# A change to a kernel

A Trainium2 kernel in Tile for eight cores. Each change is traced through the code before it is run; then its result is given, and at the end why.

## The inputs

From the reference program:

~~~python
D_MODEL = 1024
BATCH = 1
SEQ = 1024
DEPTH = 1
CHUNK = 64
N_META = 16
Q_BLOCK = 128
SB_HEADS = 8
SB_HEAD_DIM = 64
SB_WIDTH = SB_HEADS * SB_HEAD_DIM
SB_SCALE = SB_HEAD_DIM ** -0.5
HG_HEADS = 4
HG_KEY_DIM = 128
HG_VAL_DIM = 128
HG_KEY_WIDTH = HG_HEADS * HG_KEY_DIM
HG_VAL_WIDTH = HG_HEADS * HG_VAL_DIM
HG_SCALE = HG_KEY_DIM ** -0.5
N_BRANCH = 2
SPLIT_SIZES = (SB_WIDTH, SB_WIDTH, SB_WIDTH, SB_WIDTH,
               HG_KEY_WIDTH, HG_KEY_WIDTH, HG_VAL_WIDTH, HG_VAL_WIDTH,
               D_MODEL, D_MODEL)
IN_COLS = sum(SPLIT_SIZES)
EPS = 1e-6
kernel_name = "hybrid_stickbreak_hgrn2_block"
_drawn_inputs = setup_float32
def setup_float32(seed: int = 0) -> dict:
    key = jax.random.key(0)
    ks = jax.random.split(key, 10)
    f32 = jnp.float32
    x = jax.random.normal(ks[0], (BATCH, SEQ, D_MODEL), f32)
    meta = jax.random.normal(ks[1], (N_META, D_MODEL), f32)
    norm_g = 1.0 + 0.02 * jax.random.normal(ks[2], (DEPTH, D_MODEL), f32)
    w_in = jax.random.normal(ks[3], (DEPTH, D_MODEL, IN_COLS), f32) * D_MODEL ** -0.5
    w_sb_out = jax.random.normal(ks[4], (DEPTH, SB_WIDTH, D_MODEL), f32) * SB_WIDTH ** -0.5
    w_hg_out = jax.random.normal(ks[5], (DEPTH, HG_VAL_WIDTH, D_MODEL), f32) * HG_VAL_WIDTH ** -0.5
    w_out = jax.random.normal(ks[6], (DEPTH, D_MODEL, D_MODEL), f32) * D_MODEL ** -0.5
    hg_norm_g = 1.0 + 0.02 * jax.random.normal(ks[7], (DEPTH, HG_VAL_WIDTH), f32)
    hg_lb_logits = 0.1 * jax.random.normal(ks[8], (DEPTH + 1, HG_KEY_WIDTH), f32)
    final_norm_g = 1.0 + 0.02 * jax.random.normal(ks[9], (D_MODEL,), f32)
    return {"x": x, "meta": meta, "norm_g": norm_g, "w_in": w_in, "w_sb_out": w_sb_out,
            "w_hg_out": w_hg_out, "w_out": w_out, "hg_norm_g": hg_norm_g,
            "hg_lb_logits": hg_lb_logits, "final_norm_g": final_norm_g}
def setup_float32(seed=0):
    import zlib
    import numpy as np
    out = dict(_drawn_inputs(seed))
    spreads = {}
    factors = {'meta': 4.542,
     'norm_g': 5.076,
     'hg_norm_g': 8.0,
     'hg_lb_logits': 8.0,
     'final_norm_g': 2.851}
    for name, (base, spread) in spreads.items():
        noise = np.random.default_rng([zlib.crc32(name.encode()), seed]).standard_normal(out[name].shape)
        drawn = base * np.exp(spread * noise) if base else spread * noise
        out[name] = __import__('jax').numpy.asarray(drawn.astype(out[name].dtype))
    for name, factor in factors.items():
        out[name] = (out[name] * factor).astype(out[name].dtype)
    return out
def setup_inputs():
    return {k: jnp.asarray(v).astype(jnp.bfloat16) for k, v in setup_float32(0).items()}
~~~

## The kernel

This version passes the check below.

~~~python
from contextlib import ExitStack
import ml_dtypes
import numpy as np
import concourse.bass as bass
import concourse.tile as tile
from concourse import mybir
from concourse.replica_groups import get_cc_xor_peer_info
F32 = mybir.dt.float32
BF = mybir.dt.bfloat16
I32 = mybir.dt.int32
AF = mybir.ActivationFunctionType
OP = mybir.AluOpType
GROUPS = [list(range(8))]
EPS = 1e-6
NEG = -30000.0
LEVELS = (1, 2, 4, 8, 16)
def input_shard_spec():
    return {
        "hg_norm_g": (None, ("core_a", "core_b")),
        "hg_lb_logits": (None, ("core_a", "core_b")),
    }
def _const_block():
    p = np.arange(128)[:, None]
    c = np.arange(128)[None, :]
    ident = (p == c).astype(np.float32)
    negtri = -(p > c).astype(np.float32)
    negones = -np.ones((128, 128), np.float32)
    maskneg = np.where(p >= c, NEG, 0.0).astype(np.float32)
    q = p % 32
    t = np.arange(32)[None, :]
    ms = [(q == t)]
    for B in LEVELS:
        ms.append((q // (2 * B) == t // (2 * B)) & (q % (2 * B) < B) & (t % (2 * B) >= B))
    return np.concatenate([ident, -ident, negtri, negones, maskneg] + [m.astype(np.float32) for m in ms], axis=1)
def kernel(tc: tile.TileContext, ins: dict, outs: list) -> None:
    nc = tc.nc
    x, meta, w_in = ins["x"], ins["meta"], ins["w_in"]
    out = outs[0]
    consts_d = nc.inline_tensor(_const_block().astype(ml_dtypes.bfloat16), name="cblk")
    fl_np = np.zeros((8, 2), np.float32)
    fl_np[0::2, 0] = 1.0
    fl_np[1::2, 1] = 1.0
    flags_d = nc.inline_tensor(fl_np, name="cflags")
    with ExitStack() as es:
        es.enter_context(tc.manual_schedule(engines={mybir.EngineType.SP, mybir.EngineType.Activation, mybir.EngineType.PE, mybir.EngineType.DVE, mybir.EngineType.Pool}))
        pid = nc.sync.partition_id()
        hg, half = pid // 2, pid % 2
        pid_v = nc.vector.partition_id()
        half_v = pid_v % 2
        cp = es.enter_context(tc.sbuf_pool(name="cp", bufs=1))
        wp = es.enter_context(tc.sbuf_pool(name="wp", bufs=1))
        big = es.enter_context(tc.sbuf_pool(name="big", bufs=1))
        xp = es.enter_context(tc.sbuf_pool(name="xp", bufs=3))
        sm = es.enter_context(tc.sbuf_pool(name="sm", bufs=4))
        wk = es.enter_context(tc.sbuf_pool(name="wk", bufs=3))
        pp = es.enter_context(tc.psum_pool(name="pp", bufs=1))
        def mm_tile(name):
            return pp.tile([128, 512], F32, name=name, tag="mm", bufs=4)
        uAB = big.tile([128, 16, 512], BF, name="uAB", tag="u16")
        uA, uB = uAB[:, 0:8, :], uAB[:, 8:16, :]
        pair = es.enter_context(ExitStack())
        srecv = big.tile([128, 8, 128], BF, name="srecv")
        cx = pair.enter_context(tc.collective(replica_groups=GROUPS, shared_outs=[uB, srecv[:]], sems=2))
        xsem, ssem = cx.sems
        cst = cp.tile([128, 640 + 192], BF, name="cst")
        ident = cst[:, 0:128]
        negident = cst[:, 128:256]
        negtri = cst[:, 256:384]
        negones = cst[:, 384:512]
        maskneg = cst[:, 512:640]
        gT = cp.tile([128, 8], BF, name="gT")
        def load_cols(dst, start, n):
            nc.sync.dma_start(out=dst, in_=w_in[0, :, bass.ds(start, n)].rearrange("(k p) c -> p k c", p=128))
        xt = [None] * 9
        def load_x(i):
            t = xp.tile([128, 1024], BF, name="xt", tag="xt", bufs=10)
            if i == 4:
                nc.sync.dma_start(out=t[0:16, :], in_=meta[:, :])
            else:
                nc.sync.dma_start(out=t[:], in_=x[0, bass.ds(half * 512 + 128 * i, 128), :])
            xt[i] = t
        wf = wp.tile([128, 8, 128], BF, name="wf", tag="wf")
        wq = wp.tile([128, 8, 128], BF, name="wq", tag="wq")
        wig = wp.tile([128, 8, 256], BF, name="wig", tag="wig")
        wqk = wp.tile([128, 8, 128], BF, name="wqk", tag="wqk")
        wgv = wp.tile([128, 8, 128], BF, name="wgv", tag="wgv")
        load_x(0)
        load_x(1)
        load_x(4)
        nc.scalar.dma_start(out=cst[:], in_=consts_d[:, :])
        nc.scalar.dma_start(out=gT[:], in_=ins["norm_g"][0, :].rearrange("(k p) -> p k", p=128))
        pid_a = nc.scalar.partition_id()
        half_a = pid_a % 2
        load_x(2)
        load_x(3)
        load_cols(wq[:], hg * 128 + 2048, 128)
        lbl = cp.tile([128, 2], BF, name="lbl")
        nc.sync.dma_start(out=lbl[:], in_=ins["hg_lb_logits"].rearrange("a k -> k a"))
        gv = cp.tile([128, 128], BF, name="gv")
        nc.sync.dma_start(out=gv[:], in_=ins["hg_norm_g"][0:1, :].broadcast_to([128, 128]))
        load_cols(wf[:], hg * 128 + 2560, 128)
        load_cols(wig[:, :, 0:128], hg * 128 + 3072, 128)
        load_cols(wig[:, :, 128:256], hg * 128 + 3584, 128)
        load_cols(wqk[:, :, 0:64], pid * 64, 64)
        load_cols(wqk[:, :, 64:128], pid * 64 + 512, 64)
        load_cols(wgv[:, :, 0:64], pid * 64 + 1536, 64)
        load_cols(wgv[:, :, 64:128], pid * 64 + 1024, 64)
        flg = cp.tile([128, 2], F32, name="flg")
        nc.sync.dma_start(out=flg[:], in_=flags_d[bass.ds(pid, 1), :].broadcast_to([128, 2]))
        wgs = []
        def load_gate(k):
            nc.sync.dma_start(out=wgs[k][:], in_=w_in[0, :, 4096 + 512 * k:4608 + 512 * k].rearrange("(k p) c -> p k c", p=128))
        for k in range(4):
            wgs.append(wp.tile([128, 8, 512], BF, name="wg", tag="wg", bufs=4))
        wso = wp.tile([128, 4, 1024], BF, name="wso")
        who = wp.tile([128, 4, 1024], BF, name="who")
        def rsqrt_newton(name, x, w):
            z = sm.tile([128, w], F32, name="z" + name, tag="z" + name, bufs=1)
            t = sm.tile([128, w], F32, name="t" + name, tag="t" + name, bufs=1)
            nc.vector.tensor_scalar(out=z[:].bitcast(I32), in0=x.bitcast(I32), scalar1=-0.5, scalar2=1597463007.0, op0=OP.mult, op1=OP.add)
            for k in range(2):
                nc.vector.scalar_tensor_tensor(out=t[:], in0=z[:], scalar=1.0 if k == 0 else 0.25, in1=z[:], op0=OP.mult, op1=OP.mult)
                nc.vector.tensor_tensor(out=t[:], in0=t[:], in1=x, op=OP.mult)
                nc.vector.scalar_tensor_tensor(out=z[:], in0=t[:], scalar=3.0, in1=z[:], op0=OP.subtract, op1=OP.mult)
            return z
        warm = wk.tile([128, 512], BF, name="warm", tag="W", bufs=4)
        nc.vector.memset(warm[:], 0.0)
        epst = cp.tile([128, 1], F32, name="epst")
        nc.vector.memset(epst[:], EPS)
        nc.scalar.preload_act_table_set("natural_log_exp_and_others")
        Sf = big.tile([128, 528], F32, name="Sf")
        nc.vector.memset(Sf[:], 1.0)
        AT = big.tile([128, 4, 128], BF, name="AT")
        nc.vector.memset(AT[:], 0.0)
        qT = big.tile([128, 1040], BF, name="qT")
        kT = big.tile([128, 1040], BF, name="kT")
        vn = big.tile([128, 9, 128], BF, name="vn")
        for t in (qT, kT):
            nc.vector.memset(t[64:128, :].bitcast(F32), 0.0)
        nc.vector.memset(vn[:].bitcast(F32), 0.0)
        qb = {}
        kb = {}
        for B in (0,) + LEVELS + (32, 64):
            qb[B] = big.tile([128, 512], BF, name=f"qb{B}", tag=f"qb{B}")
            kb[B] = big.tile([128, 512], BF, name=f"kb{B}", tag=f"kb{B}")
            if B in LEVELS:
                nc.gpsimd.memset(qb[B][:], 0.0)
                nc.gpsimd.memset(kb[B][:], 0.0)
        gfull = cp.tile([128, 8, 128], BF, name="gfull")
        nc.gpsimd.tensor_copy(out=gfull[:], in_=gT[:].unsqueeze(2).broadcast_to([128, 8, 128]))
        lbd = cp.tile([128, 1], F32, name="lbd")
        nc.gpsimd.tensor_tensor(out=lbd[:], in0=lbl[:, 0:1], in1=lbl[:, 1:2], op=OP.subtract)
        uM = big.tile([128, 8, 16], BF, name="uM")
        rows = [128, 128, 128, 128, 16]
        xst, ptt = {}, {}
        ssb = sm.tile([128, 9], F32, name="ssb", tag="ssb", bufs=1)
        lnb = sm.tile([128, 9], F32, name="lnb", tag="lnb", bufs=1)
        rsb = sm.tile([128, 9], F32, name="rsb", tag="rsb", bufs=1)
        nc.vector.memset(ssb[:, 4:5], 1.0)
        def sumsq(i):
            n = rows[i]
            if i == 1:
                junk = wk.tile([128, 1024], BF, name="junkv", tag="tmp", bufs=3)
                nc.vector.scalar_tensor_tensor(out=junk[0:n, :], in0=xt[i][0:n, :], scalar=1.0 / 1024, in1=xt[i][0:n, :], op0=OP.mult, op1=OP.mult, accum_out=ssb[0:n, i:i + 1])
            else:
                junk = wk.tile([128, 1024], BF, name="junk", tag="junk", bufs=1)
                nc.scalar.activation(out=junk[0:n, :], in_=xt[i][0:n, :], func=AF.Square, scale=1.0 / 32, accum_out=ssb[0:n, i:i + 1])
        def rstd(a, b):
            nc.scalar.activation(out=lnb[:, a:b], in_=ssb[:, a:b], func=AF.Ln, bias=epst[:])
            nc.scalar.activation(out=rsb[:, a:b], in_=lnb[:, a:b], func=AF.Exp, scale=-0.5)
        def scale(i):
            n = rows[i]
            xst[i] = xp.tile([128, 1024], BF, name="xs", tag="xs", bufs=3)
            nc.vector.tensor_scalar(out=xst[i][0:n, :], in0=xt[i][0:n, :], scalar1=rsb[0:n, i:i + 1], scalar2=None, op0=OP.mult)
        def transp(i):
            n = rows[i]
            ptt[i] = pp.tile([128, 8, 128], BF, name="ptr", tag="ptr", bufs=2)
            for k in range(8):
                nc.tensor.transpose(ptt[i][:, k, 0:n], xst[i][0:n, 128 * k:128 * k + 128], ident[0:n, 0:n])
        def evac(i):
            n = rows[i]
            if i == 4:
                dst = uM[:]
            else:
                dst = uA[:, :, 128 * i:128 * i + 128]
            nc.vector.tensor_tensor(out=dst, in0=ptt[i][:, :, 0:n], in1=gfull[:, :, 0:n], op=OP.mult)
        pw = mm_tile("pw")
        def warm_up(k):
            for _ in range(k):
                nc.tensor.matmul(pw[:], warm[:, 0:128], warm[:], start=True, stop=True)
        warm_up(11)
        def proj(ps, w, u, n):
            for k in range(8):
                nc.tensor.matmul(ps, w[:, k, :], u[:, k, 0:n], start=(k == 0), stop=(k == 7))
        sumsq(0)
        rstd(0, 1)
        sumsq(1)
        rstd(1, 2)
        sumsq(2)
        rstd(2, 3)
        sumsq(3)
        rstd(3, 4)
        sumsq(4)
        rstd(4, 5)
        scale(0)
        transp(0)
        warm_up(2)
        scale(1)
        transp(1)
        warm_up(2)
        evac(0)
        scale(2)
        transp(2)
        warm_up(2)
        evac(1)
        scale(3)
        transp(3)
        evac(2)
        evac(3)
        scale(4)
        thl = cp.tile([128, 1], F32, name="thl")
        nc.scalar.activation(out=thl[:], in_=lbd[:], func=AF.Tanh, scale=0.5)
        psq = mm_tile("psq")
        proj(psq[:, 0:256], wq, uA, 256)
        for k in range(8):
            nc.tensor.matmul(psq[:, 256:512], wq[:, k, :], uA[:, k, 256:512], start=(k == 0), stop=(k == 7))
        transp(4)
        evac(4)
        c0 = cp.tile([128, 1], F32, name="c0")
        nc.vector.tensor_scalar(out=c0[:], in0=thl[:], scalar1=0.25, scalar2=0.75, op0=OP.mult, op1=OP.add)
        c1 = cp.tile([128, 1], F32, name="c1")
        nc.vector.tensor_scalar(out=c1[:], in0=thl[:], scalar1=-0.25, scalar2=0.25, op0=OP.mult, op1=OP.add)
        nc1 = cp.tile([128, 1], F32, name="nc1")
        nc.vector.tensor_scalar(out=nc1[:], in0=thl[:], scalar1=0.25, scalar2=-0.25, op0=OP.mult, op1=OP.add)
        for arm in tc.SwitchCoreId([mybir.EngineType.Pool], n=128):
            to = get_cc_xor_peer_info(arm.logical, 1, node_id_4=arm.node_id_4)
            cx.remote_dma(uB, uA, remote_sem=xsem, pid=to.peer_pid, routing_id=to.peer_routing_id, dma_engine_mask=to.peer_dma_mask)
        gvs = cp.tile([128, 128], BF, name="gvs")
        nc.gpsimd.tensor_scalar(out=gvs[:], in0=gv[:], scalar1=0.5 ** 5 * 128.0 ** -0.5, scalar2=None, op0=OP.mult)
        def pair_done():
            cx.wait_inc(xsem, 16, acquire=[uB])
        sig = big.tile([128, 528], F32, name="sig", tag="sig")
        qf = big.tile([128, 512], F32, name="qf")
        sq = wk.tile([128, 512], F32, name="sq", tag="tmp", bufs=3)
        nc.scalar.activation(out=sq[:], in_=psq[:], func=AF.Tanh, scale=0.5)
        nc.vector.scalar_tensor_tensor(out=qf[:], in0=sq[:], scalar=1.0, in1=psq[:], op0=OP.add, op1=OP.mult)
        for k in range(4):
            nc.vector.tensor_copy(out=wgs[k][:, 0, 0:1], in_=qf[:, 0:1])
            load_gate(k)
        psf = mm_tile("psf")
        proj(psf[:], wf, uA, 512)
        psm = mm_tile("psm")
        proj(psm[:, 0:16], wf, uM, 16)
        nc.scalar.activation(out=sig[:, 16:528], in_=psf[:], func=AF.Tanh, scale=0.5)
        nc.scalar.activation(out=sig[:, 0:16], in_=psm[:, 0:16], func=AF.Tanh, scale=0.5)
        f = big.tile([128, 528], F32, name="f")
        kk = big.tile([128, 528], F32, name="kk")
        nc.scalar.activation(out=kk[:], in_=sig[:], func=AF.Identity, scale=nc1[:], bias=c1[:])
        nc.vector.tensor_scalar(out=f[:], in0=sig[:], scalar1=c1[:], scalar2=c0[:], op0=OP.mult, op1=OP.add)
        nc.gpsimd.tensor_scalar(out=kk[:, 0:16], in0=kk[:, 0:16], scalar1=flg[:, 0:1], scalar2=None, op0=OP.mult)
        def level(B):
            a = 0 if B <= 8 else 16
            na = (528 - a) // (2 * B)
            def v(t, off):
                return t[:, off:].rearrange("p (n h b) -> p n h b", h=2, b=B)
            nc.gpsimd.tensor_tensor(out=v(qb[B], 0)[:, :, 1, :], in0=v(qf, 0)[:, :, 1, :], in1=v(f, 16)[:, :, 1, :], op=OP.mult)
            if B == 1:
                nc.vector.tensor_copy(out=v(kb[B], 0)[:, :, 0, :], in_=v(kk, 16)[:, :, 0, :])
            else:
                nc.vector.tensor_tensor(out=v(kb[B], 0)[:, :, 0, :], in0=v(kk, 16)[:, :, 0, :], in1=v(Sf, 16)[:, :, 0, :], op=OP.mult)
            Sv, Pv = v(Sf, a), v(f, a)
            sh = [128, na, B]
            if B == 1:
                nc.vector.tensor_copy(out=Sv[:, :, 0, :], in_=Pv[:, :, 1, :])
            else:
                nc.vector.tensor_tensor(out=Sv[:, :, 0, :], in0=Sv[:, :, 0, :], in1=Pv[:, :, 1, B - 1:B].broadcast_to(sh), op=OP.mult)
            nc.vector.tensor_tensor(out=Pv[:, :, 1, :], in0=Pv[:, :, 1, :], in1=Pv[:, :, 0, B - 1:B].broadcast_to(sh), op=OP.mult)
        inat = big.tile([128, 5, 128], BF, name="inat")
        gn = big.tile([128, 4, 128], BF, name="gn")
        sgvs = []
        def ig_pair(c2):
            ps = mm_tile("psi")
            for c in range(2):
                o = 256 * c2 + 128 * c
                for k in range(8):
                    nc.tensor.matmul(ps[:, 256 * c:256 * c + 256], uA[:, k, o:o + 128], wig[:, k, :], start=(k == 0), stop=(k == 7))
            pv = ps[:].rearrange("p (c w v) -> p c w v", c=2, w=2)
            sgg = wk.tile([128, 256], F32, name="sgg", tag="sgg", bufs=2)
            sgv = sgg[:].rearrange("p (c v) -> p c v", c=2)
            nc.scalar.activation(out=sgv, in_=pv[:, :, 1, :], func=AF.Tanh, scale=0.5)
            nc.scalar.activation(out=inat[:, 1 + 2 * c2:3 + 2 * c2, :], in_=pv[:, :, 0, :], func=AF.Copy)
            sgvs.append((sgv, pv))
        def ig_gate(c2):
            sgv, pv = sgvs[c2]
            nc.vector.scalar_tensor_tensor(out=sgv, in0=sgv, scalar=1.0, in1=pv[:, :, 1, :], op0=OP.add, op1=OP.mult)
        def ig_gn(c2):
            nc.gpsimd.tensor_tensor(out=gn[:, 2 * c2:2 * c2 + 2, :], in0=sgvs[c2][0], in1=gvs[:].unsqueeze(1).broadcast_to([128, 2, 128]), op=OP.mult)
        level(1)
        level(2)
        uO = big.tile([128, 8, 128], BF, name="uO")
        ig_pair(0)
        ig_gate(0)
        level(4)
        ig_pair(1)
        psm = mm_tile("psm")
        for k in range(8):
            nc.tensor.matmul(psm[0:16, 0:128], uM[:, k, :], wig[:, k, 0:128], start=(k == 0), stop=(k == 7))
        nc.scalar.activation(out=inat[0:16, 0, :], in_=psm[0:16, 0:128], func=AF.Copy)
        pair_done()
        ig_gate(1)
        level(8)
        nc.vector.tensor_copy(out=uO[:, :, bass.ds(half_v * 64, 64)], in_=uA[:, :, bass.ds(pid_v * 64, 64)])
        nc.vector.tensor_copy(out=uO[:, :, bass.ds(64 - half_v * 64, 64)], in_=uB[:, :, bass.ds(pid_v * 64, 64)])
        level(16)
        vT = big.tile([64, 1040], BF, name="vT", tag="vT")
        sgT = big.tile([64, 1040], BF, name="sgT")
        sgd = {}
        def sb_qk(u, fa):
            ps = mm_tile("ps")
            proj(ps[:], wqk, u, 512)
            nc.scalar.activation(out=qT[0:64, bass.ds(fa * 512 + 16, 512)], in_=ps[0:64, :], func=AF.Copy, scale=0.125)
            nc.scalar.activation(out=kT[0:64, bass.ds(fa * 512 + 16, 512)], in_=ps[64:128, :], func=AF.Copy)
        def sb_gv(u, fa, fv, middle=None):
            ps = mm_tile("ps")
            for k in range(8):
                if k == 4 and middle:
                    middle()
                nc.tensor.matmul(ps[:], wgv[:, k, :], u[:, k, :], start=(k == 0), stop=(k == 7))
            sgm = wk.tile([64, 512], F32, name="sgm", tag="tmp", bufs=3)
            nc.scalar.activation(out=sgm[:], in_=ps[0:64, :], func=AF.Tanh, scale=0.5)
            nc.scalar.activation(out=vT[:, bass.ds(fa * 512 + 16, 512)], in_=ps[64:128, :], func=AF.Copy, scale=0.25)
            return lambda: nc.vector.scalar_tensor_tensor(out=sgT[:, bass.ds(fv * 512 + 16, 512)], in0=sgm[:], scalar=1.0, in1=ps[0:64, :], op0=OP.add, op1=OP.mult)
        sb_qk(uA, half_a)
        level(32)
        fin = sb_gv(uA, half_a, half_v)
        level(64)
        kS = big.tile([128, 528], BF, name="kS")
        nc.vector.tensor_tensor(out=kS[:], in0=kk[:], in1=Sf[:], op=OP.mult)
        Pf = f
        fin()
        qP = big.tile([128, 512], BF, name="qP")
        nc.gpsimd.tensor_tensor(out=qP[:], in0=qf[:], in1=Pf[:, 16:528], op=OP.mult)
        nc.gpsimd.tensor_copy(out=qb[0][:], in_=qf[:])
        nc.gpsimd.tensor_copy(out=kb[0][:], in_=kk[:, 16:528])
        ig_gn(0)
        ig_gn(1)
        sb_qk(uB, 1 - half_a)
        def hg_tile(name):
            return pp.tile([128, 512], F32, name=name, tag="hg", bufs=1)
        kSn = big.tile([128, 5, 128], BF, name="kSn")
        ptk = pp.tile([128, 8, 128], BF, name="ptb", tag="hg", bufs=1)
        def kS_transposes():
            nc.tensor.transpose(ptk[0:16, 0, :], kS[:, 0:16], ident)
            for c in range(4):
                nc.tensor.transpose(ptk[:, 1 + c, :], kS[:, 16 + 128 * c:144 + 128 * c], ident)
        fin = sb_gv(uB, 1 - half_a, 1 - half_v, kS_transposes)
        nc.vector.tensor_copy(out=kSn[0:16, 0, :], in_=ptk[0:16, 0, :])
        nc.vector.tensor_copy(out=kSn[:, 1:5, :], in_=ptk[:, 1:5, :])
        pS = hg_tile("pS")
        nc.tensor.matmul(pS[:, 0:128], kSn[0:16, 0, :], inat[0:16, 0, :], start=True, stop=True)
        pD = pp.tile([128, 512], F32, name="pD", tag="pav", bufs=1)
        for c in range(4):
            nc.tensor.matmul(pD[:, 128 * c:128 * c + 128], kSn[:, 1 + c, :], inat[:, 1 + c, :], start=True, stop=True)
        S1 = big.tile([128, 128], F32, name="S1")
        send = big.tile([128, 128], BF, name="send")
        nc.vector.tensor_copy(out=S1[:], in_=pS[:, 0:128])
        cur = S1
        for c in range(4):
            last = 16 + 128 * c + 127
            nx = send if c == 3 else wk.tile([128, 128], F32, name="Sl", tag="Sl", bufs=2)
            nc.vector.scalar_tensor_tensor(out=nx[:], in0=cur[:], scalar=Pf[:, last:last + 1], in1=pD[:, 128 * c:128 * c + 128], op0=OP.mult, op1=OP.add)
            cur = nx
        inc = cx.remote_dma_broadcast_einops(srecv[:], send[:], remote_sem=ssem, repeat="R p f -> S p R f")
        fin()
        D = big.tile([128, 512], F32, name="D")
        nc.vector.tensor_copy(out=D[:], in_=pD[:])
        wo = wp.tile([128, 8, 1024], BF, name="wo")
        for t in (who, wso, wo):
            nc.vector.tensor_copy(out=t[:, 0, 0:1], in_=D[:, 0:1])
        nc.sync.dma_start(out=who[:], in_=ins["w_hg_out"][0].rearrange("(r p) c -> p r c", p=128))
        nc.sync.dma_start(out=wso[:], in_=ins["w_sb_out"][0].rearrange("(r p) c -> p r c", p=128))
        nc.sync.dma_start(out=wo[:], in_=ins["w_out"][0].rearrange("(r p) c -> p r c", p=128))
        gfin = cp.tile([128, 1024], BF, name="gfin")
        nc.sync.dma_start(out=gfin[:], in_=ins["final_norm_g"][:].unsqueeze(0).broadcast_to([128, 1024]))
        xown = big.tile([128, 1024], BF, name="xown")
        for g in range(2):
            nc.sync.dma_start(out=xown[64 * g:64 * g + 64, :], in_=x[0, bass.ds(pid * 64 + 512 * g, 64), :])
        sgate = big.tile([128, 16, 128], BF, name="sgate")
        gate_ps = {}
        def gate_mm(c4, lo=0, hi=4):
            if lo == 0:
                gate_ps[c4] = pp.tile([128, 512], F32, name="gps", tag="ptr", bufs=2)
            for c in range(lo, hi):
                for k in range(8):
                    nc.tensor.matmul(gate_ps[c4][:, 128 * c:128 * c + 128], wgs[c4][:, k, 128 * c:128 * c + 128], uO[:, k, :], start=(k == 0), stop=(k == 7))
        def gate_act(c4):
            nc.scalar.activation(out=sgate[:, 4 * c4:4 * c4 + 4, :], in_=gate_ps[c4][:].rearrange("p (c t) -> p c t", t=128), func=AF.Tanh, scale=0.5)
        a2 = None
        def intra(b0, lv):
            nonlocal a2
            pa = hg_tile("pa") if b0 == 0 else pp.tile([128, 512], F32, name="pa2", tag="pav", bufs=1)
            for bi, B in enumerate(lv):
                for c in range(4):
                    for j in range(4):
                        o = 128 * c + 32 * j
                        nc.tensor.matmul(pa[32 * j:32 * j + 32, 128 * bi + 32 * c:128 * bi + 32 * c + 32], kb[B][:, o:o + 32], qb[B][:, o:o + 32], start=True, stop=True, tile_position=(0, 32 * j))
            nl = len(lv)
            am = wk.tile([128, 4, 4, 32], F32, name="am", tag="tmp", bufs=3)
            mk = cst[:, 640 + 32 * b0:640 + 32 * (b0 + nl)].rearrange("p (l t) -> p l t", t=32).unsqueeze(2).broadcast_to([128, nl, 4, 32])
            nc.vector.tensor_tensor(out=am[:, 0:nl, :, :], in0=pa[:, 0:128 * nl].rearrange("p (l c t) -> p l c t", l=nl, t=32), in1=mk, op=OP.mult)
            if b0 == 0:
                a2 = wk.tile([128, 2, 4, 32], F32, name="a2", tag="sgg", bufs=2)
                nc.gpsimd.tensor_tensor(out=a2[:], in0=am[:, 0:2, :, :], in1=am[:, 2:4, :, :], op=OP.add)
            else:
                nc.gpsimd.tensor_tensor(out=a2[:], in0=a2[:], in1=am[:, 0:2, :, :], op=OP.add)
        def intra_fin():
            for j in range(4):
                sl = slice(32 * j, 32 * j + 32)
                nc.gpsimd.tensor_tensor(out=AT[sl, :, sl], in0=a2[sl, 0, :, :], in1=a2[sl, 1, :, :], op=OP.add)
        def intra_big():
            pa = hg_tile("pa")
            for c in range(4):
                for j in (0, 2):
                    o = 128 * c + 32 * j
                    nc.tensor.matmul(pa[32 * j:32 * j + 32, 32 * c:32 * c + 32], kb[32][:, o:o + 32], qb[32][:, o + 32:o + 64], start=True, stop=True, tile_position=(0, 32 * j))
            for c in range(4):
                o = 128 * c
                nc.tensor.matmul(pa[0:64, 128 + 64 * c:192 + 64 * c], kb[64][:, o:o + 64], qb[64][:, o + 64:o + 128], start=True, stop=True)
            for j in (0, 2):
                nc.vector.tensor_copy(out=AT[32 * j:32 * j + 32, :, 32 * j + 32:32 * j + 64], in_=pa[32 * j:32 * j + 32, 0:128].rearrange("p (c t) -> p c t", t=32))
            nc.vector.tensor_copy(out=AT[0:64, :, 64:128], in_=pa[0:64, 128:384].rearrange("p (c t) -> p c t", t=64))
        LS = {}
        AC = {}
        slots = []
        spare = [(big, "sig"), (wp, "wf"), (wp, "wqk"), (wp, "wgv"), (wp, "wig"), (big, "vT"), (xp, "xs"), (xp, "xs"), (xp, "xs")]
        def half_slot():
            if not slots:
                if spare:
                    pool, tag = spare.pop()
                    pair = pool.tile([128, 1024], BF, name="S" + tag, tag=tag, bufs=3 if tag == "xs" else 1)
                else:
                    pair = xp.tile([128, 1024], BF, name="S", tag="xt", bufs=10)
                slots.extend([pair[:, 512:1024], pair[:, 0:512]])
            return slots.pop()
        Zp = {}
        def scores(g, j):
            t0 = max(16 + 512 * g, 128 * j)
            t1 = 528 + 512 * g
            n = 128 if j < 8 else 16
            ps = mm_tile("pz")
            d1 = min(t1, 128 * j + 128)
            diag = d1 > t0
            nc.tensor.matmul(ps[0:n, 0:t1 - t0], kT[:, 128 * j:128 * j + n], qT[:, t0:t1], start=True, stop=not diag)
            if diag:
                nc.tensor.matmul(ps[0:n, 0:d1 - t0], ident[0:n, 0:n], maskneg[0:n, t0 - 128 * j:d1 - 128 * j], start=False, stop=True)
            Zp[g, j] = (ps, diag, t0, t1 - t0, n)
        def soft(g, j):
            ps, diag, t0, w, n = Zp[g, j]
            S, L = half_slot(), half_slot()
            if g == 0 or diag:
                nc.scalar.activation(out=S[0:n, 0:w], in_=ps[0:n, 0:w], func=AF.Softplus)
                nc.scalar.activation(out=L[0:n, 0:w], in_=ps[0:n, 0:w], func=AF.Softplus, scale=-1.0)
            else:
                spf = wk.tile([128, 512], F32, name="spf", tag="tmp", bufs=3)
                nc.scalar.activation(out=spf[0:n, 0:w], in_=ps[0:n, 0:w], func=AF.Softplus)
                nc.vector.tensor_tensor(out=L[0:n, 0:w], in0=spf[0:n, 0:w], in1=ps[0:n, 0:w], op=OP.subtract)
                nc.gpsimd.tensor_copy(out=S[0:n, 0:w], in_=spf[0:n, 0:w])
            LS[g, j] = (S, L, t0, w, n)
        def accum(g, j):
            S1_, _, u0, uw, un = LS[g, j + 1]
            if (g, j + 1) in AC:
                a = half_slot()
                pa_, pu0, puw = AC[g, j + 1]
                if pu0 > u0:
                    nc.vector.tensor_copy(out=a[:, 0:pu0 - u0], in_=S1_[:, 0:pu0 - u0])
                nc.vector.tensor_tensor(out=a[:, pu0 - u0:uw], in0=S1_[:, pu0 - u0:uw], in1=pa_[:, 0:puw], op=OP.add)
                AC[g, j] = (a, u0, uw)
            elif un < 128:
                a = xp.tile([128, 16], BF, name=f"ac{g}_{j}", tag=f"ac{g}_{j}", bufs=1)
                nc.vector.memset(a[:], 0.0)
                nc.vector.tensor_copy(out=a[0:un, 0:uw], in_=S1_[0:un, 0:uw])
                AC[g, j] = (a, u0, uw)
            else:
                AC[g, j] = (S1_, u0, uw)
        psm = mm_tile("psm")
        proj(psm[:, 0:16], wqk, uM, 16)
        proj(psm[:, 16:32], wgv, uM, 16)
        nc.scalar.activation(out=kT[0:64, 0:16], in_=psm[64:128, 0:16], func=AF.Copy)
        nc.scalar.activation(out=vT[:, 0:16], in_=psm[64:128, 16:32], func=AF.Copy, scale=0.25)
        scores(1, 3)
        scores(1, 2)
        gate_mm(0)
        scores(1, 1)
        scores(1, 0)
        ptv = pp.tile([128, 9, 64], BF, name="ptv", tag="hg", bufs=1)
        for j in range(9):
            n = 128 if j < 8 else 16
            nc.tensor.transpose(ptv[0:n, j, :], vT[:, 128 * j:128 * j + n], ident[0:64, 0:64])
        for j in (3, 2, 1, 0):
            soft(1, j)
        nc.scalar.activation(out=vn[:, 0:8, 0:64], in_=ptv[:, 0:8, :], func=AF.Copy)
        nc.scalar.activation(out=vn[0:16, 8, 0:64], in_=ptv[0:16, 8, :], func=AF.Copy)
        cx.wait_inc(ssem, inc, acquire=[srecv[:]])
        pair.close()
        intra(0, (0, 1, 2, 4))
        intra(4, (8, 16))
        intra_fin()
        def score(g, j):
            scores(g, j)
            soft(g, j)
        Sc = []
        def hg_state():
            cur = big.tile([128, 128], F32, name="Sin")
            nc.vector.scalar_tensor_tensor(out=cur[:].unsqueeze(1), in0=srecv[:, bass.ds(pid_v // 2 * 2, 1), :], scalar=flg[:, 1:2], in1=S1[:].unsqueeze(1), op0=OP.mult, op1=OP.add)
            for c in range(4):
                sb_ = wk.tile([128, 128], BF, name="Sb", tag="Sb", bufs=4)
                nc.vector.tensor_copy(out=sb_[:], in_=cur[:])
                Sc.append(sb_)
                if c < 3:
                    last = 16 + 128 * c + 127
                    nx = wk.tile([128, 128], F32, name="Sl2", tag="Sl2", bufs=2)
                    nc.vector.scalar_tensor_tensor(out=nx[:], in0=cur[:], scalar=Pf[:, last:last + 1], in1=D[:, 128 * c:128 * c + 128], op0=OP.mult, op1=OP.add)
                    cur = nx
        def hg_out_mm():
            po = hg_tile("po")
            for c in range(4):
                nc.tensor.matmul(po[:, 128 * c:128 * c + 128], AT[:, c, :], inat[:, 1 + c, :], start=True, stop=False)
                nc.tensor.matmul(po[:, 128 * c:128 * c + 128], qP[:, 128 * c:128 * c + 128], Sc[c][:], start=False, stop=True)
            return po
        yhT = big.tile([128, 512], BF, name="yhT", tag="kb1")
        yh = big.tile([128, 4, 128], BF, name="yh", tag="qb1")
        hss = sm.tile([128, 4], F32, name="hss", tag="hss", bufs=1)
        def hg_square(po):
            for c in range(4):
                junk = wk.tile([128, 1024], BF, name="junk", tag="junk", bufs=1)
                nc.scalar.activation(out=junk[:, 0:128], in_=po[:, 128 * c:128 * c + 128], func=AF.Square, scale=0.5 / 128.0, accum_out=hss[:, c:c + 1])
        def hg_norm(po):
            nc.vector.tensor_scalar(out=hss[:], in0=hss[:], scalar1=EPS, scalar2=None, op0=OP.add)
            hsd = rsqrt_newton("h", hss[:], 4)
            for c in range(4):
                nc.vector.scalar_tensor_tensor(out=yh[:, c, :], in0=po[:, 128 * c:128 * c + 128], scalar=hsd[:, c:c + 1], in1=gn[:, c, :], op0=OP.mult, op1=OP.mult)
        def hg_transpose():
            ptr = pp.tile([128, 8, 128], BF, name="ptb", tag="hg", bufs=1)
            for c in range(4):
                nc.tensor.transpose(ptr[:, c, :], yh[:, c, :], ident)
            nc.vector.tensor_copy(out=yhT[:], in_=ptr[:, 0:4, :].rearrange("p c t -> p (c t)"))
        for j in (8, 7, 6, 5):
            score(1, j)
            accum(1, j - 1)
        intra_big()
        gate_mm(1, 0, 1)
        score(1, 4)
        accum(1, 3)
        hg_state()
        gate_mm(1, 1, 2)
        score(0, 4)
        accum(0, 3)
        accum(1, 2)
        score(0, 3)
        accum(0, 2)
        accum(1, 1)
        gate_mm(1, 2, 3)
        score(0, 2)
        accum(0, 1)
        accum(1, 0)
        po = hg_out_mm()
        gate_mm(1, 3, 4)
        score(0, 1)
        accum(0, 0)
        hg_square(po)
        score(0, 0)
        gate_act(0)
        hg_norm(po)
        every = big.tile([128, 8, 1024], BF, name="every", tag="u16")
        nc.gpsimd.memset(every[:].bitcast(F32), 0.0)
        ysT = wp.tile([64, 8, 2, 64], BF, name="ysT", tag="wq")
        Wt = {}
        def weights(g, j):
            S, L, t0, w, n = LS[g, j]
            pe = mm_tile("pe")
            nc.tensor.matmul(pe[0:n, 0:w], negident[0:n, 0:n], L[0:n, 0:w], start=True, stop=False)
            more = (g, j) in AC
            nc.tensor.matmul(pe[0:n, 0:w], negtri[0:n, 0:n], S[0:n, 0:w], start=False, stop=not more)
            if more:
                a, u0, uw = AC[g, j]
                nc.tensor.matmul(pe[0:n, u0 - t0:w], negones[:, 0:n], a[:, 0:uw], start=False, stop=True)
            Wt[g, j] = wk.tile([128, 512], BF, name="W", tag="W", bufs=4)
            nc.scalar.activation(out=Wt[g, j][0:n, 0:w], in_=pe[0:n, 0:w], func=AF.Exp)
        seq = [(1, j) for j in (4, 3, 2, 1, 0, 5, 6, 7, 8)] + [(0, j) for j in range(5)]
        pavs = {1: pp.tile([128, 512], F32, name="pav", tag="pav", bufs=1)}
        def av(i):
            g, j = seq[i]
            S, L, t0, w, n = LS[g, j]
            first = i == 0 or seq[i - 1][0] != g
            last = i + 1 == len(seq) or seq[i + 1][0] != g
            g0 = 16 + 512 * g
            if first and g == 0:
                pavs[0] = mm_tile("pav0")
            nc.tensor.matmul(pavs[g][:, t0 - g0:512], vn[0:n, j, :], Wt[g, j][0:n, 0:w], start=first, stop=last)
            if last:
                nc.vector.tensor_tensor(out=ysT[:, :, g, :], in0=pavs[g][0:64, :].rearrange("p (s t) -> p s t", t=64), in1=sgT[:, 16 + 512 * g:528 + 512 * g].rearrange("p (s t) -> p s t", t=64), op=OP.mult)
        for i in range(len(seq)):
            weights(*seq[i])
            if i == 1:
                gate_act(1)
            if i == 2:
                gate_mm(2)
                hg_transpose()
            if i == 4:
                gate_act(2)
            if i == 6:
                gate_mm(3)
            if i == 8:
                gate_act(3)
            if i >= 2:
                av(i - 2)
        av(len(seq) - 2)
        av(len(seq) - 1)
        nc.scalar.preload_act_table_set("natural_log_exp_and_others")
        yhr = big.tile([128, 8, 64], BF, name="yhr")
        ysr = big.tile([64, 8, 128], BF, name="ysr")
        with tc.collective(replica_groups=GROUPS, shared_outs=[yhr[:], ysr[:]], sems=2) as cc:
            r1, r2 = cc.sems
            i1 = cc.remote_dma_broadcast_einops(yhr[:], yhT[:].rearrange("p (s t) -> p s t", s=8), remote_sem=r1, rearrange="R p S t -> S p R t")
            i2 = cc.remote_dma_broadcast_einops(ysr[:], ysT[:].rearrange("p s g t -> p s (g t)"), remote_sem=r2, rearrange="R p S t -> S p R t")
            cc.wait_inc(r1, i1, acquire=[yhr[:]])
            cc.wait_inc(r2, i2, acquire=[ysr[:]])
        def merge_and_project():
            ys2 = big.tile([128, 4, 128], BF, name="ys2")
            ysv = ysr[:].rearrange("p (r two) t -> p r two t", two=2)
            nc.vector.tensor_copy(out=ys2[0:64, :, :], in_=ysv[:, :, 0, :])
            nc.vector.tensor_copy(out=ys2[64:128, :, :], in_=ysv[:, :, 1, :])
            mT = wp.tile([128, 8, 128], BF, name="mT", tag="wqk")
            t2s = []
            pfs = []
            for n2 in range(2):
                pf = pp.tile([128, 512], F32, name=f"pf{n2}", tag="ptr", bufs=2)
                nc.tensor.matmul(pf[:], ident, xown[:, 512 * n2:512 * n2 + 512], start=True, stop=False)
                pfs.append(pf)
            for c2 in range(2):
                p2 = mm_tile("p2")
                for c in range(4):
                    ct = 4 * c2 + c
                    for r in range(4):
                        nc.tensor.matmul(p2[:, 128 * c:128 * c + 128], who[:, r, 128 * ct:128 * ct + 128], yhr[:, 2 * r:2 * r + 2, :], start=(r == 0), stop=(r == 3))
                t2 = wk.tile([128, 512], BF, name="t2", tag="t2", bufs=2)
                nc.vector.scalar_tensor_tensor(out=t2[:], in0=sgate[:, 8 + 4 * c2:12 + 4 * c2, :].rearrange("p c t -> p (c t)"), scalar=1.0, in1=p2[:], op0=OP.add, op1=OP.mult)
                t2s.append(t2)
            for c2 in range(2):
                p1 = mm_tile("p1")
                for c in range(4):
                    ct = 4 * c2 + c
                    for r in range(4):
                        nc.tensor.matmul(p1[:, 128 * c:128 * c + 128], wso[:, r, 128 * ct:128 * ct + 128], ys2[:, r, :], start=(r == 0), stop=(r == 3))
                t1 = wk.tile([128, 512], BF, name="t1", tag="t1", bufs=1)
                nc.vector.scalar_tensor_tensor(out=t1[:], in0=sgate[:, 4 * c2:4 * c2 + 4, :].rearrange("p c t -> p (c t)"), scalar=1.0, in1=p1[:], op0=OP.add, op1=OP.mult)
                nc.vector.tensor_tensor(out=mT[:, 4 * c2:4 * c2 + 4, :].rearrange("p c t -> p (c t)"), in0=t1[:], in1=t2s[c2][:], op=OP.add)
            for c2 in range(2):
                for n2 in range(2):
                    for ct in range(4 * c2, 4 * c2 + 4):
                        nc.tensor.matmul(pfs[n2][:], mT[:, ct, :], wo[:, ct, 512 * n2:512 * n2 + 512], start=False, stop=(ct == 7))
            fss = sm.tile([128, 2], F32, name="fss", tag="fss", bufs=1)
            hg_ = wp.tile([128, 1024], F32, name="hf", tag="wig")
            for n2 in range(2):
                sl = slice(512 * n2, 512 * n2 + 512)
                junk = wk.tile([128, 1024], BF, name="junk", tag="junk", bufs=1)
                nc.scalar.activation(out=junk[:, 0:512], in_=pfs[n2][:], func=AF.Square, scale=1.0 / 32, accum_out=fss[:, n2:n2 + 1])
                nc.vector.tensor_tensor(out=hg_[:, sl], in0=pfs[n2][:], in1=gfin[:, sl], op=OP.mult)
            fv = sm.tile([128, 1], F32, name="fv", tag="fv", bufs=1)
            nc.gpsimd.tensor_tensor(out=fv[:], in0=fss[:, 0:1], in1=epst[:], op=OP.add)
            fln = sm.tile([128, 1], F32, name="fln", tag="fln", bufs=1)
            nc.scalar.activation(out=fln[:], in_=fss[:, 1:2], func=AF.Ln, bias=fv[:])
            fsd = sm.tile([128, 1], F32, name="fsd", tag="fsd", bufs=1)
            nc.scalar.activation(out=fsd[:], in_=fln[:], func=AF.Exp, scale=-0.5)
            ob = wp.tile([128, 1024], BF, name="ob", tag="wgv")
            nc.vector.tensor_scalar(out=ob[:, 0:512], in0=hg_[:, 0:512], scalar1=fsd[:], scalar2=None, op0=OP.mult)
            nc.scalar.activation(out=ob[:, 512:1024], in_=hg_[:, 512:1024], func=AF.Copy, scale=fsd[:])
            return ob
        with tc.collective(replica_groups=GROUPS, shared_outs=[every[:]], sems=4) as cc:
            ob = merge_and_project()
            sems = list(cc.sems)
            for arm in tc.SwitchCoreId([mybir.EngineType.Pool], n=128):
                rank = arm.logical % 8
                if rank == 0:
                    cc.wait_entry_barrier(synchronizes=[every[:]])
                for h in range(4):
                    cs = slice(256 * h, 256 * h + 256)
                    if rank == 0:
                        total = sum(get_cc_xor_peer_info(arm.logical + q, q, node_id_4=arm.node_id_4).peer_dma_mask.bit_count() for q in range(1, 8))
                        cc.wait_inc(sems[h], total, acquire=[every[:, :, cs]])
                    else:
                        to = get_cc_xor_peer_info(arm.logical, rank, node_id_4=arm.node_id_4)
                        cc.remote_dma(every[:, rank, cs], ob[:, cs], remote_sem=sems[h], pid=to.peer_pid, routing_id=to.peer_routing_id, dma_engine_mask=to.peer_dma_mask)
        for g in range(2):
            gs = slice(64 * g, 64 * g + 64)
            nc.sync.dma_start(out=out[0, 512 * g:512 * g + 64, :], in_=ob[gs, :])
        for h in range(4):
            cs = slice(256 * h, 256 * h + 256)
            for g in range(2):
                gs = slice(64 * g, 64 * g + 64)
                (nc.scalar if g else nc.sync).dma_start(out=out[0, 512 * g + 64:512 * g + 512, cs].rearrange("(r t) c -> t r c", t=64), in_=every[gs, 1:8, cs])
~~~

## The check

Each version is built for the chip and then run in the instruction-level simulator with its race detector on. The run must end, and the outputs must be finite and agree with the reference within bounds. A version can fail by a data race, a semaphore race, a deadlock, NaN or inf, wrong values, a read of memory that it has not written, or a refusal by the build. The simulator fills memory that was never written with NaN and refuses most reads of bytes that still belong to an earlier tile. Tile gives a tile its slot at its first write; tiles of one tag take their slots in the order in which the code first writes them, while other ready work may be reordered; a deadlock over slots is found when the kernel is built.

## Change 1, to the kernel above

~~~diff
--- before.py
+++ after.py
@@ -320,11 +320,9 @@
             proj(ps[:], wqk, u, 512)
             nc.scalar.activation(out=qT[0:64, bass.ds(fa * 512 + 16, 512)], in_=ps[0:64, :], func=AF.Copy, scale=0.125)
             nc.scalar.activation(out=kT[0:64, bass.ds(fa * 512 + 16, 512)], in_=ps[64:128, :], func=AF.Copy)
-        def sb_gv(u, fa, fv, middle=None):
+        def sb_gv(u, fa, fv):
             ps = mm_tile("ps")
             for k in range(8):
-                if k == 4 and middle:
-                    middle()
                 nc.tensor.matmul(ps[:], wgv[:, k, :], u[:, k, :], start=(k == 0), stop=(k == 7))
             sgm = wk.tile([64, 512], F32, name="sgm", tag="tmp", bufs=3)
             nc.scalar.activation(out=sgm[:], in_=ps[0:64, :], func=AF.Tanh, scale=0.5)
@@ -347,15 +345,25 @@
         sb_qk(uB, 1 - half_a)
         def hg_tile(name):
             return pp.tile([128, 512], F32, name=name, tag="hg", bufs=1)
+        sgate = big.tile([128, 16, 128], BF, name="sgate")
+        gate_ps = {}
+        def gate_mm(c4, lo=0, hi=4):
+            if lo == 0:
+                gate_ps[c4] = pp.tile([128, 512], F32, name="gps", tag="ptr", bufs=2)
+            for c in range(lo, hi):
+                for k in range(8):
+                    nc.tensor.matmul(gate_ps[c4][:, 128 * c:128 * c + 128], wgs[c4][:, k, 128 * c:128 * c + 128], uO[:, k, :], start=(k == 0), stop=(k == 7))
+        def gate_act(c4):
+            nc.scalar.activation(out=sgate[:, 4 * c4:4 * c4 + 4, :], in_=gate_ps[c4][:].rearrange("p (c t) -> p c t", t=128), func=AF.Tanh, scale=0.5)
         kSn = big.tile([128, 5, 128], BF, name="kSn")
         ptk = pp.tile([128, 8, 128], BF, name="ptb", tag="hg", bufs=1)
-        def kS_transposes():
-            nc.tensor.transpose(ptk[0:16, 0, :], kS[:, 0:16], ident)
-            for c in range(4):
-                nc.tensor.transpose(ptk[:, 1 + c, :], kS[:, 16 + 128 * c:144 + 128 * c], ident)
-        fin = sb_gv(uB, 1 - half_a, 1 - half_v, kS_transposes)
+        fin = sb_gv(uB, 1 - half_a, 1 - half_v)
+        for c in range(-1, 4):
+            lo, n = (0, 16) if c < 0 else (16 + 128 * c, 128)
+            nc.tensor.transpose(ptk[0:n, 1 + c, :], kS[:, lo:lo + n], ident)
         nc.vector.tensor_copy(out=kSn[0:16, 0, :], in_=ptk[0:16, 0, :])
         nc.vector.tensor_copy(out=kSn[:, 1:5, :], in_=ptk[:, 1:5, :])
+        gate_mm(0, 0, 2)
         pS = hg_tile("pS")
         nc.tensor.matmul(pS[:, 0:128], kSn[0:16, 0, :], inat[0:16, 0, :], start=True, stop=True)
         pD = pp.tile([128, 512], F32, name="pD", tag="pav", bufs=1)
@@ -385,16 +393,6 @@
         xown = big.tile([128, 1024], BF, name="xown")
         for g in range(2):
             nc.sync.dma_start(out=xown[64 * g:64 * g + 64, :], in_=x[0, bass.ds(pid * 64 + 512 * g, 64), :])
-        sgate = big.tile([128, 16, 128], BF, name="sgate")
-        gate_ps = {}
-        def gate_mm(c4, lo=0, hi=4):
-            if lo == 0:
-                gate_ps[c4] = pp.tile([128, 512], F32, name="gps", tag="ptr", bufs=2)
-            for c in range(lo, hi):
-                for k in range(8):
-                    nc.tensor.matmul(gate_ps[c4][:, 128 * c:128 * c + 128], wgs[c4][:, k, 128 * c:128 * c + 128], uO[:, k, :], start=(k == 0), stop=(k == 7))
-        def gate_act(c4):
-            nc.scalar.activation(out=sgate[:, 4 * c4:4 * c4 + 4, :], in_=gate_ps[c4][:].rearrange("p (c t) -> p c t", t=128), func=AF.Tanh, scale=0.5)
         a2 = None
         def intra(b0, lv):
             nonlocal a2
@@ -489,17 +487,11 @@
         nc.scalar.activation(out=vT[:, 0:16], in_=psm[64:128, 16:32], func=AF.Copy, scale=0.25)
         scores(1, 3)
         scores(1, 2)
-        gate_mm(0)
+        gate_mm(0, 2, 4)
         scores(1, 1)
         scores(1, 0)
-        ptv = pp.tile([128, 9, 64], BF, name="ptv", tag="hg", bufs=1)
-        for j in range(9):
-            n = 128 if j < 8 else 16
-            nc.tensor.transpose(ptv[0:n, j, :], vT[:, 128 * j:128 * j + n], ident[0:64, 0:64])
         for j in (3, 2, 1, 0):
             soft(1, j)
-        nc.scalar.activation(out=vn[:, 0:8, 0:64], in_=ptv[:, 0:8, :], func=AF.Copy)
-        nc.scalar.activation(out=vn[0:16, 8, 0:64], in_=ptv[0:16, 8, :], func=AF.Copy)
         cx.wait_inc(ssem, inc, acquire=[srecv[:]])
         pair.close()
         intra(0, (0, 1, 2, 4))
@@ -544,31 +536,39 @@
             for c in range(4):
                 nc.tensor.transpose(ptr[:, c, :], yh[:, c, :], ident)
             nc.vector.tensor_copy(out=yhT[:], in_=ptr[:, 0:4, :].rearrange("p c t -> p (c t)"))
-        for j in (8, 7, 6, 5):
-            score(1, j)
-            accum(1, j - 1)
+        hg_state()
+        score(1, 8)
+        score(1, 7)
+        ptv = pp.tile([128, 9, 64], BF, name="ptv", tag="pav", bufs=1)
+        for j in range(9):
+            n = 128 if j < 8 else 16
+            nc.tensor.transpose(ptv[0:n, j, :], vT[:, 128 * j:128 * j + n], ident[0:64, 0:64])
+        score(1, 6)
+        score(1, 5)
         intra_big()
         gate_mm(1, 0, 1)
         score(1, 4)
-        accum(1, 3)
-        hg_state()
+        for j in (7, 6, 5, 4, 3):
+            accum(1, j)
         gate_mm(1, 1, 2)
         score(0, 4)
         accum(0, 3)
         accum(1, 2)
         score(0, 3)
+        po = hg_out_mm()
         accum(0, 2)
         accum(1, 1)
         gate_mm(1, 2, 3)
         score(0, 2)
         accum(0, 1)
         accum(1, 0)
-        po = hg_out_mm()
-        gate_mm(1, 3, 4)
         score(0, 1)
         accum(0, 0)
+        nc.scalar.activation(out=vn[:, 0:8, 0:64], in_=ptv[:, 0:8, :], func=AF.Copy)
+        nc.scalar.activation(out=vn[0:16, 8, 0:64], in_=ptv[0:16, 8, :], func=AF.Copy)
+        score(0, 0)
+        gate_mm(1, 3, 4)
         hg_square(po)
-        score(0, 0)
         gate_act(0)
         hg_norm(po)
         every = big.tile([128, 8, 1024], BF, name="every", tag="u16")
@@ -603,7 +603,7 @@
             weights(*seq[i])
             if i == 1:
                 gate_act(1)
-            if i == 2:
+            if i == 3:
                 gate_mm(2)
                 hg_transpose()
             if i == 4:
@@ -612,8 +612,9 @@
                 gate_mm(3)
             if i == 8:
                 gate_act(3)
-            if i >= 2:
-                av(i - 2)
+            if i >= 3:
+                av(i - 3)
+        av(len(seq) - 3)
         av(len(seq) - 2)
         av(len(seq) - 1)
         nc.scalar.preload_act_table_set("natural_log_exp_and_others")
~~~

### Trace

1. Hunks in order.
 - `sb_gv` loses `middle`; the matmul group on its `mm` tile is now uninterrupted.
 - `sgate`, `gate_ps`, `gate_mm` and `gate_act` are defined earlier. The five kS transposes become a loop after `sb_gv`. `gate_mm(0, 0, 2)` is added (PSUM tag `ptr`, 2 slots).
 - `gate_mm(0)` becomes `gate_mm(0, 2, 4)`. The `ptv` block (tag `hg`) and the two `vn` copies leave the place before `soft(1, 3..0)` and the place just after it.
 - `hg_state` moves ahead of `score(1, 8)`. `ptv` returns with tag `pav`, after `score(1, 7)`. The accums 7..3 are batched after `score(1, 4)`. `hg_out_mm`, the `vn` copies and `hg_square` move.
 - `gate_mm(2)` and `hg_transpose` move from i == 2 to i == 3. `av` lags by 3 instead of 2, with one extra tail call.

2. The kS loop. c = -1 gives lo, n = 0, 16: `ptk[0:16, 0, :]` from `kS[:, 0:16]`. c = 0 gives 16, 128 into `ptk[:, 1, :]`; c = 3 gives 400, 128 into `ptk[:, 4, :]`, ending at column 528, the width of kS. These are the removed transposes exactly, and the `kSn` copies still follow them.

3. The early half of gate 0. Who writes `uO` and `wgs[0]` before it? `uO` comes from the two DVE copies before `level(16)`, and `wgs[0]` from `load_gate(0)` on the SP queue; both stand earlier in the code. Tag `ptr` was held by `ptt[0..4]`, each read by its `evac`. Does splitting the bank between c = 1 and c = 2 lose sums? Every 128-column group runs k = 0..7 whole before the next `start`. The Trainium skill's PSUM page says `first_mm` clears written-bits and not data, so columns 0..255 survive. The next `ptr` tile is gate 1, in the second slot; gate 2 at i = 3 follows `gate_act(0)`, and gate 3 at i = 6 follows `gate_act(1)`. Balanced.

4. Tag `hg` (one slot) now runs ptk, pS, pa, pa of `intra_big`, po, ptr of `hg_transpose`. po is written after `score(0, 3)` and last read by `hg_norm`; the next `hg` tile is at i = 3. `AT` is complete before po, since `intra_fin` and `intra_big` stand before it, and `Sc` has four tiles from `hg_state` in the 4-slot tag `Sb`. No cycle in this tag.

5. Tag `pav` (one slot) now runs pD, pa2, ptv, pavs[1]. pa2 is written in `intra(4, (8, 16))` and released by that call's DVE multiply into `am`. ptv therefore needs that DVE multiply done. ptv is read by the two `vn` copies before `score(0, 0)`, and pavs[1] is first written in `av(0)` at i = 3. The order of first writes is consistent by itself.

6. The bytes of `vT`: who else uses tag `vT`? `spare` ends with `(big, "vT"), (xp, "xs"), (xp, "xs"), (xp, "xs")` and is popped from the end. Each pair gives two halves and each `soft` takes two, so one `soft` takes one pair:
 - soft(1, 3): xs
 - soft(1, 2): xs
 - soft(1, 1): xs
 - soft(1, 0): `big`, tag `vT`, one buffer.
 Before the change the nine transposes that read `vT` stood ahead of all four. Now soft(1, 0) comes first in code order. Does its first write have to wait for the moved transposes?

7. For g = 1, j = 0: t0 = 528 and d1 = 128, so `diag` is false and the `else` branch runs. ACT writes spf. DVE then makes the first write into the new tile, `nc.vector.tensor_tensor(out=L[0:n, 0:w], ...)`; Pool writes S afterwards. The tile needs the single `vT` slot, whose tenant is still to be read by `nc.tensor.transpose(ptv[0:n, j, :], vT[:, ...])`. So this DVE instruction waits for PE to finish the ptv transposes.

8. Can PE reach them while DVE stands there? After `scores(1, 0)`, PE runs intra(0): pa in `hg`, freed by the S1 copy. Then intra(4): pa2 in `pav`, freed by the pD readers, which are earlier on DVE. Then the matmuls of scores (1, 8) and (1, 7) need two `mm` slots. The four slots hold pz of (1, 3), (1, 2), (1, 1), (1, 0); the first two are released by soft(1, 3) and soft(1, 2), already past on ACT and DVE. So PE arrives at the first ptv transpose.

9. That transpose needs the `pav` slot, held by pa2. The release of pa2 is `nc.vector.tensor_tensor(out=am[:, 0:nl, :, :], in0=pa[...], ...)` in intra(4), a DVE instruction standing after soft(1, 0) in the code. `manual_schedule` names SP, Activation, PE, DVE and Pool, hence DVE keeps the written order. The cycle is:
 - DVE soft(1, 0) write of L waits for slot `vT`, thus for the ptv transposes on PE
 - PE ptv waits for slot `pav`, thus for the DVE `am` multiply of pa2
 - that multiply waits its turn behind soft(1, 0) on DVE.

10. Could the slot be had otherwise? `bufs=3 if tag == "xs" else 1` gives one buffer for `vT`, and the pool gives `vT` itself one. An overwrite without waiting would need the tile released before its last reader, which slot tracking does not grant. If DVE work could be hoisted, the `am` multiply might run first: its tag `tmp` has three slots, and the sequence spf(1, 3), spf(1, 2), spf(1, 1), spf(1, 0), am, am gives the last am the slot of spf(1, 1), already free. So the cycle rests on the fixed DVE order, which the `manual_schedule` line naming DVE asks for.

11. The rest, briefly. Tag `W` has 4 slots: at trip i, weights(i) needs the slot of trip i - 4, and av(i - 4) ran in trip i - 1. At i = 13, av(10) runs, and the tail runs av(11), av(12), av(13): all 14 are covered. pav0 is taken from `mm` at av(9), i = 12, when earlier pe tiles have their Exp behind them. Half slots: 28 from soft, 7 from g = 1 and 3 from g = 0, so 38 halves or 19 pairs, against 9 spare plus 10 `xt`. Every accum still follows the scores and the earlier accum that it reads. These parts hold.

12. Weighing. One fault was found: moving the `vT` readers behind soft(1, 0), which reuses the slot of `vT`, while ptv took tag `pav` behind pa2. It depends on no timing. The forecast is a deadlock over slots, found when the kernel is built; the remaining doubt is whether the builder holds DVE strictly to code order.

Verdict before the run: it deadlocks (chance of passing: 8 in 100).

### Result

The version deadlocked.

~~~text
concourse.bass_interp.DeadlockException: Deadlock detected!
Tile SvT_770 (needed by I-774, InstTensorCopy from kernel.py::465) is waiting for a slot of tag 'vT' of pool 'big' (bufs=1); all of that tag's slots are held by vT_587.
Tile ptv_916 (needed by I-917, InstMatmult from kernel.py::545) is waiting for a slot of tag 'pav' of pool 'pp' (bufs=1); all of that tag's slots are held by pa2_845.
If the tiles on a line above must be live at the same time, raise bufs= for their tag or give some of them another tag.
Core 0, ins I-775, InstRemoteWaitInc from kernel.py::495 deadlocked waiting for instruction I-774, InstTensorCopy from kernel.py::465 to start in instruction I-775
Core 0, ins I-842, InstTensorTensor from kernel.py::408 deadlocked waiting for instruction I-773, InstTensorTensor from kernel.py::464 to start in instruction I-842
Core 0, ins I-844, InstTensorTensor from kernel.py::411 deadlocked waiting for instruction I-842, InstTensorTensor from kernel.py::408 to complete in instruction I-844
Core 0, ins I-844, InstTensorTensor from kernel.py::411 deadlocked waiting for instruction I-775, InstRemoteWaitInc from kernel.py::495 to start in instruction I-844
Core 0, ins I-879, InstTensorTensor from kernel.py::408 deadlocked waiting for instruction I-842, InstTensorTensor from kernel.py::408 to start in instruction I-879
Core 0, ins I-880, InstTensorTensor from kernel.py::413 deadlocked waiting for instruction I-879, InstTensorTensor from kernel.py::408 to complete in instruction I-880
Core 0, ins I-880, InstTensorTensor from kernel.py::413 deadlocked waiting for instruction I-844, InstTensorTensor from kernel.py::411 to complete in instruction I-880
Core 0, ins I-881, InstTensorTensor from kernel.py::417 deadlocked waiting for instruction I-880, InstTensorTensor from kernel.py::413 to complete in instruction I-881
[cut]
~~~

## Trying a fix

Steps 6 to 9 found it: SvT_770 is soft(1, 0)'s pair, wanting the slot of vT_587; ptv_916 wants pav from pa2_845, whose multiply I-879 queues behind I-773. Taking vT last from spare postpones its reuse to soft(1, 4), behind the moved transposes.

~~~diff
--- before.py
+++ after.py
@@ -431,5 +431,5 @@
         AC = {}
         slots = []
-        spare = [(big, "sig"), (wp, "wf"), (wp, "wqk"), (wp, "wgv"), (wp, "wig"), (big, "vT"), (xp, "xs"), (xp, "xs"), (xp, "xs")]
+        spare = [(big, "vT"), (big, "sig"), (wp, "wf"), (wp, "wqk"), (wp, "wgv"), (wp, "wig"), (xp, "xs"), (xp, "xs"), (xp, "xs")]
         def half_slot():
             if not slots:
~~~

The softs of (1, 0), (1, 8), (1, 7), (1, 6) and (1, 5) now take wig, wgv, wqk, wf and sig, whose readers all stand earlier. The ninth pair, vT, goes to soft(1, 4), after the ptv transposes. Those wait only for pa2's multiply, which no longer waits for them. Slot counts and space stay the same. The remaining risk is a second fault in the reordered tail that this deadlock hid; its tags hg, ptr, W and mm recount cleanly. Chance of passing: 90 in 100.

The patched version passed the check.

The run confirms that the ring is gone and showed no second fault; the patched version was not run on a chip. The patch cures the fault for the check and keeps every move of the change. `soft(1, 4)` must wait for the transposes, but that gives up no freedom: the matmuls of its scores stand behind them on PE anyway. "Those wait only for pa2's multiply" is false, since they also wait for the earlier ACT copies into `vT`. Putting the `ptv` block before `soft(1, 0)` would undo that move.

## Why change 1 failed

The deciding rule is that a tile gets its slot at its first write, once the earlier tenant's readers are done, and that an engine in fixed order cannot fetch a later instruction to free it. The `manual_schedule` line that names DVE fixes that order. In the earlier kernel the nine transposes stood before all four softs, which protected the reuse of the slot of `vT`.

On a chip. The build stops while the instructions are being ordered, so no program exists and nothing reaches a chip.

The trace in hindsight. The forecast was right, and steps 6 and 9 decided it. The recounts of steps 10 and 11 hold: 28 + 7 + 3 = 38 halves, 19 pairs against 9 + 10, and the last `am` takes the slot of spf(1, 1). Step 7 follows the DVE write of `L`, while the message names the Pool copy of `S`; both halves lie in one tile. The doubt in steps 10 and 12, whether DVE keeps the written order, is settled by the `am` multiplies that the message shows queued behind the write of `L`. The patched version passed, so no second fault lay behind the deadlock.

To carry over. When a tile's readers are moved later in a kernel with a fixed engine order, pop any list that recycles its tag by hand and see where the new tenant's first write falls. If no other slot of the tag is free, it is safe, after those readers or ahead of them, only if no reader needs anything that stands behind that write on its engine. If the readers' output tile also changes tag, check that the reader freeing that tag's slot does not stand behind the new tenant's write.
